# A change to a kernel

A Trainium2 kernel in raw Bass. Each change is traced through the code before it is run; then its result is given, and at the end why.

## The inputs

From the reference program:

~~~python
D_MODEL = 1024
BATCH = 1
SEQ = 256
DEPTH = 2
RMS_EPS = 1e-6
CONV_WIDTH = 4
N_BRANCH = 3
LRU_WIDTH = 1024
LRU_BLOCKS = 16
LRU_BLOCK_DIM = LRU_WIDTH // LRU_BLOCKS
LRU_C = 8.0
GDN_HEADS = 8
GDN_DK = 128
GDN_DV = 128
GDN_QK_WIDTH = GDN_HEADS * GDN_DK
GDN_V_WIDTH = GDN_HEADS * GDN_DV
GDN_CHUNK = 64
RWKV_HEADS = 16
RWKV_HD = 64
RWKV_WIDTH = RWKV_HEADS * RWKV_HD
RWKV_DECAY_RANK = 64
RWKV_ICLR_RANK = 64
RWKV_GATE_RANK = 128
RWKV_GN_EPS = 64e-5
RWKV_SIZES = (RWKV_WIDTH, RWKV_WIDTH, RWKV_WIDTH, RWKV_DECAY_RANK, RWKV_ICLR_RANK, RWKV_GATE_RANK)
RWKV_IN_WIDTH = sum(RWKV_SIZES)
RWKV_OFFSETS = tuple(sum(RWKV_SIZES[:i + 1]) for i in range(len(RWKV_SIZES) - 1))
IN_SIZES = (LRU_WIDTH, LRU_WIDTH, 2 * GDN_QK_WIDTH + GDN_V_WIDTH, GDN_V_WIDTH, GDN_HEADS, GDN_HEADS, RWKV_IN_WIDTH, N_BRANCH * D_MODEL)
IN_WIDTH = sum(IN_SIZES)
IN_OFFSETS = tuple(sum(IN_SIZES[:i + 1]) for i in range(len(IN_SIZES) - 1))
PEER_HEADS = 8
PEER_NKEYS = 128
~~~

The reference program's inputs, by name, type and shape:

~~~text
x: float32 [1, 256, 1024]
norm_mix_w: float32 [2, 1024]
norm_ffn_w: float32 [2, 1024]
final_norm_w: float32 [1024]
w_in: float32 [2, 1024, 12560]
lru_conv_w: float32 [2, 4, 1024]
lru_conv_b: float32 [2, 1024]
lru_w_a: float32 [2, 16, 64, 64]
lru_b_a: float32 [2, 1024]
lru_w_x: float32 [2, 16, 64, 64]
lru_b_x: float32 [2, 1024]
lru_lambda: float32 [2, 1024]
gdn_conv_w: float32 [2, 4, 3072]
gdn_a_log: float32 [2, 8]
gdn_dt_bias: float32 [2, 8]
gdn_norm_w: float32 [2, 128]
rwkv_mu: float32 [2, 3328]
rwkv_w0: float32 [2, 1024]
rwkv_w_up: float32 [2, 64, 1024]
rwkv_a0: float32 [2, 1024]
rwkv_a_up: float32 [2, 64, 1024]
rwkv_g_up: float32 [2, 128, 1024]
rwkv_k_k: float32 [2, 1024]
rwkv_k_a: float32 [2, 1024]
rwkv_r_k: float32 [2, 16, 64]
rwkv_lnx_w: float32 [2, 1024]
rwkv_lnx_b: float32 [2, 1024]
merge_b: float32 [2, 3072]
p_lru: float32 [2, 1024, 1024]
p_gdn: float32 [2, 1024, 1024]
p_rwkv: float32 [2, 1024, 1024]
w_out: float32 [2, 1024, 1024]
peer_wq: float32 [2, 1024, 2048]
peer_keys: float32 [2, 8, 2, 128, 128]
peer_u: float32 [2, 16384, 1024]
peer_v: float32 [2, 16384, 1024]
~~~

## The kernel

This version passes the check below. Parts that the changes do not touch are left out, as marked.

~~~python
import math
from contextlib import ExitStack
import concourse.bass as bass
from concourse import mybir
F32 = mybir.dt.float32
U32 = mybir.dt.uint32
F32R = mybir.dt.float32r
ALU = mybir.AluOpType
ACT = mybir.ActivationFunctionType
AX = mybir.AxisListType
P = 128
T = 256
D = 1024
KT = D // P
NB = T // P
# ... lines 16 to 20 left out
CH = 64
# ... lines 22 to 35 left out
        self.sem, self.book, self.name, self.looped, self.n = sem, book, name, looped, 0
# ... lines 37 to 42 left out
    def one(self, label=None):
        self.n += 1
        if label:
            self.book[self.name, label] = self.n
        return 1
# ... lines 48 to 52 left out
    def at(self, label, i=0):
        return (i + 1) * self.per() + self.index(label) if self.looped else self.index(label)
# ... lines 55 to 63 left out
def _program(nc, ctx, A, out, book):
# ... lines 65 to 81 left out
        at = sum(n for other, n in CONST_COLS[:[x for x, _ in CONST_COLS].index(name)])
# ... lines 83 to 88 left out
    after = const("after")
# ... lines 90 to 98 left out
        return nc.alloc_sbuf_tensor_at(name, [P, *shape], F32, offset=arena_at + 4 * at)
    x_parts = split_pair("x_parts", MIXER, 2, KT, T)
    w_parts = split_pair("w_parts", MIXER + 2 * KT * T, 2, 2, KT * P)
# ... lines 102 to 108 stand in the diff
    class Region:
        def __init__(self, at):
            self.at_ = at
# ... lines 112 to 123 left out
    xn = base(KT, T)
    PEER = base.at_
    ya, yb, yc = base(KT, T), base(KT, T), base(KT, T)
# ... lines 127 to 135 left out
    def rmsnorm(tag, w, dst, ahead=None):
        V, E, S, G = steps(tag + "_vec"), steps(tag + "_pe"), steps(tag + "_act"), steps(tag + "_pool")
        r = Region(BRANCH)
        sq, hw, rs, root = r(KT, T), r(KT, T), r(T), r(1)
# ... lines 140 to 142 left out
        with nc.Block() as block:
# ... lines 144 to 148 left out
            def _(v):
                for k in range(0, KT // 2, 2):
                    v.tensor_tensor(sq[:, k:k + 2], h[:, k:k + 2], h[:, k:k + 2], ALU.mult).then_inc(V.sem, V.one(f"sq{k}"))
# ... lines 152 to 159 left out
            def _(te):
                turn(te, banks[1], 3)
                for n, k in enumerate((0, 2, 4, 6)):
                    te.wait_ge(*((V.sem, V.at(f"sq{k}")) if k < KT // 2 else (S.sem, S.at(f"sq{k}"))))
# ... lines 164 to 169 left out
            def _(a):
                for k in range(KT // 2, KT, 2):
                    a.activation(sq[:, k:k + 2], h[:, k:k + 2], ACT.Square).then_inc(S.sem, S.one(f"sq{k}"))
                for k in range(KT):
                    a.activation(hw[:, k], h[:, k], ACT.Copy, scale=w[:, k:k + 1]).then_inc(S.sem, S.one("hw"))
# ... lines 175 to 185 left out
    def project(te, ps, slot, x=None, ks=range(KT)):
# ... lines 187 to 190 left out
    class Split:
# ... lines 192 to 194 left out
        def cols(self, half):
            return slice(half * KT * P // 2, (half + 1) * KT * P // 2)
        def round(self, a, raw, n, parity, halves=(0, 1)):
            for half in halves:
                a.wait_ge(self.used, 2 * n + half + 1)
                a.activation(f32r(w_parts[:, 0, parity, self.cols(half)]), raw[:, self.cols(half)], ACT.Copy).then_inc(self.high, 1)
        def rest(self, v, raw, n, parity, halves=(0, 1)):
            for half in halves:
                v.wait_ge(self.high, 2 * n + half + 1)
                v.tensor_tensor(f32r(w_parts[:, 1, parity, self.cols(half)]), raw[:, self.cols(half)],
                                w_parts[:, 0, parity, self.cols(half)], ALU.subtract).then_inc(self.low, 1)
        def free(self, sp, n):
            sp.wait_ge(self.low, 2 * n + 2)
        def project(self, te, ps, n, parity, part, x_parts=x_parts):
# ... lines 209 to 220 left out
        def skip(self, engine, sem, n, tiles, prime=0):
            engine.wait_ge(sem, prime + 2 * n)
            engine.sem_inc(sem, 2 * tiles)
    def softplus_exp(a, S, x, e, tag):
        a.activation(e, x, ACT.Abs).then_inc(S.sem, S.one())
        a.wait_ge(S.sem, S.now())
        a.activation(e, e, ACT.Exp, scale=-1.0).then_inc(S.sem, S.one(tag + "_e"))
# ... lines 228 to 245 left out
    class Lru:
# ... lines 247 to 255 left out
        def tensor(self, te, between):
            S, E = self.S, self.E
            te.wait_ge(self.pload, 32)
            for k in range(KT):
                if k >= 2:
                    te.wait_ge(S.sem, S.at(f"i{k - 2}"))
                te.matmul(banks[4 + k % 2][:, 0:T], self.wax[:, k, 0, :], yb[:, k, :], start=True, stop=True)\
                    .then_inc(E.sem, E.one(f"r{k}"))
                te.matmul(banks[6 + k % 2][:, 0:T], self.wax[:, k, 1, :], yb[:, k, :], start=True, stop=True)\
                    .then_inc(E.sem, E.one(f"i{k}"))
                between(k)
# ... lines 267 to 270 left out
        def scalar(self, a, tile, between):
            V, S, E, par, c, rr, aa, bb = self.V, self.S, self.E, self.par, self.c, self.rr, self.aa, self.bb
            for k in range(KT):
                a.wait_ge(E.sem, E.at(f"r{k}"))
                a.activation(rr[:, k, :], banks[4 + k % 2][:, 0:T], ACT.Sigmoid, bias=par[:, k, c["ba"]:c["ba"] + 1])\
                    .then_inc(S.sem, S.one(f"r{k}"))
                a.wait_ge(E.sem, E.at(f"i{k}"))
# ... lines 278 to 298 stand in the diff
        def vector_first(self, v):
            V, S, lam_n = self.V, self.S, self.small[0]
            v.wait_ge(self.pload, 32)
# ... lines 302 to 306 left out
        def vector(self, v, tile, between):
            V, S, rr, ii, aa, bb = self.V, self.S, self.rr, self.ii, self.aa, self.bb
            spl = self.small[4]
            for k in range(KT):
                v.wait_ge(S.sem, S.at(f"i{k}"))
# ... lines 312 to 334 stand in the diff
                    .then_inc(V.sem, V.one("scan"))
            v.wait_ge(V.sem, V.now())
            v.wait_ge(S.sem, S.at("gelu"))
            v.tensor_tensor(ya, ya, rr, ALU.mult).then_inc(V.sem, V.one("ya"))
# ... lines 339 to 341 left out
    def invert64_pe(te, E, S, V, G, i, NLM, T_, TT, X, bX, bY, bYT, fill, whole=False):
# ... lines 343 to 348 left out
        for lev in range(1, N_LEVELS):
# ... lines 350 to 353 left out
            blocks(bX, NLM[:, lev - 1], T_).then_inc(E.sem, E.one(f"{t}X"))
            fill(lev, 0)
            te.wait_ge(S.sem, S.at(f"{t}X", i))
# ... lines 357 to 359 left out
            if whole or lev < N_LEVELS - 1:
                blocks(bY, TT, X).then_inc(E.sem, E.one(f"{t}Y"))
            blocks(bYT, X, TT).then_inc(E.sem, E.one(f"{t}YT"))
            fill(lev, 1)
    def invert64_act(a, E, S, i, X, bX, fill):
        for lev in range(1, N_LEVELS):
            a.wait_ge(E.sem, E.at(f"inv{lev}X", i))
            a.activation(X, bX[:, 0:4 * CH].rearrange("p (m c) -> p m c", m=4), ACT.Copy).then_inc(S.sem, S.one(f"inv{lev}X"))
            fill(lev)
    def invert64_vec(v, E, V, i, T_, TT, bY, bYT, fill, whole=None):
# ... lines 370 to 394 left out
    def gdn_first_loads(sp, l):
        sp.dma_start(gdn_made.wab, A["gdn_ab"][l]).then_inc(gdn_params, 16)
# ... lines 397 to 428 left out
    def rwkv_phase(l):
        NI = KT
        VA, SA, EA = steps("rwA_vec", True), steps("rwA_act", True), steps("rwA_pe", True)
        V, S, E, G = steps("rwB_vec", True), steps("rwB_act", True), steps("rwB_pe", True), steps("rwB_pool", True)
        VF, SF, EF = steps("rwF_vec", True), steps("rwF_act", True), steps("rwF_pe", True)
        W = Split("rw")
        x_high, x_low = lsem("rw_x_high"), lsem("rw_x_low")
# ... lines 436 to 438 left out
        V0, S0, E0 = steps("rw0_vec"), steps("rw0_act"), steps("rw0_pe")
# ... lines 440 to 449 left out
        Z = r_(3, T)
        WA, SG = r_(T), r_(T)
        (kkr, sq, sg, cs, cm, Pm, Pp, Pi, rs, aa, kk, kf, kp, rk, nb, NBt, KH, bv, gt, y) = (r_(T) for _ in range(20))
# ... lines 453 to 457 left out
        T_, TT, X = r_(4, CH), r_(4, CH), r_(4, CH)
# ... lines 459 to 462 left out
        ends = r_(4)
# ... lines 464 to 467 left out
        b2, b3, b4, b5, b6, b7 = banks[2:8]
# ... lines 469 to 474 left out
        with nc.Block() as block:
# ... lines 476 to 511 left out
            def pe_piece(te, i, j, first=False):
                s, part = divmod(j, 4)
                if part == 0:
                    if s == 2:
                        te.wait_ge(VA.sem, VA.at("shift0", i))
                    elif not first:
                        te.wait_ge(*((SF.sem, SF.at("f0", i - 1)) if s == 0 else (VF.sem, VF.at("tap3", i - 1))))
                W.project(te, ps_in[s], tile("rkv"[s], i), parity("rkv"[s]), part)
# ... lines 520 to 525 left out
                te.wait_ge(VA.sem, VA.at("sq", i))
# ... lines 527 to 553 left out
                v.tensor_tensor(sq, kkr, kkr, ALU.mult).then_inc(VA.sem, VA.one("sq"))
# ... lines 555 to 600 left out
            def act_round(a, i, *whats, halves=(0, 1)):
                for what in whats:
                    s = "rkv".find(what)
                    a.wait_ge(loaded[s] if s >= 0 else loaded_f[int(what[1])], 16 * i + 16)
                    W.round(a, ring[:, s if s >= 0 else F_SLOT + int(what[1])], tile(what, i), parity(what), halves)
            def vec_rest(v, i, what, halves=(0, 1)):
                s = "rkv".find(what)
                W.rest(v, ring[:, s if s >= 0 else F_SLOT + int(what[1])], tile(what, i), parity(what), halves)
            def act_side(a, i, n):
# ... lines 610 to 615 left out
                elif n == 1:
                    a.activation(yb[:, i], f_bank[n], ACT.Identity, bias=lru_par[:, i, lc["cb"]:lc["cb"] + 1],
                                 scale=lru_par[:, i, lc["w3"]:lc["w3"] + 1]).then_inc(SF.sem, SF.one("f1"))
# ... lines 619 to 974 left out
            def _(v):
                for n, k in enumerate(range(0, KT, KT // 2)):
                    v.wait_ge(x_high, n + 1)
                    v.tensor_tensor(f32r(x_parts[:, 1, k:k + KT // 2]), xn[:, k:k + KT // 2], x_parts[:, 0, k:k + KT // 2], ALU.subtract)\
                        .then_inc(x_low, 1)
# ... lines 980 to 1028 left out
    def gdn_phase(l):
        NI = 4
        VA, SA, EA = steps("gdA_vec", True), steps("gdA_act", True), steps("gdA_pe")
        W = Split("gd")
        V, S, E, G = steps("gdB_vec", True), steps("gdB_act", True), steps("gdB_pe", True), steps("gdB_pool", True)
        VG, EG = steps("gdG_vec", True), steps("gdG_pe", True)
        V0, S0, E0 = steps("gd0_vec"), steps("gd0_act"), steps("gd0_pe")
# ... lines 1036 to 1038 left out
        par, nw, wab, rows = gdn_made.par, gdn_made.nw, gdn_made.wab, gdn_made.rows
        ab = r_(NB, 16)
# ... lines 1041 to 1043 left out
        Z = r_(8, T)
# ... lines 1045 to 1051 left out
        sq = Region(r_.at_)(4, T)
        NLM = r_(5, 4, CH)
        T_, TT, X = r_(4, CH), r_(4, CH), r_(4, CH)
# ... lines 1055 to 1057 left out
        O = r_(NB, 2, P)
        O4 = O.rearrange("p b h c -> p (b h) c")
        assert r_.at_ <= GDN_ROOM
        b2, b3, b4, b5, b6, b7 = banks[2:8]
        four = lambda b: b[:, :].rearrange("p (m c) -> p m c", m=4)
        qs = Z[:, 0:2].rearrange("p h (b c) -> p (h b) c", b=NB)
        ks = Z[:, 2:4].rearrange("p h (b c) -> p (h b) c", b=NB)
        bc4 = lambda x: x.unsqueeze(1).to_broadcast([P, 4, P])
        with nc.Block() as block:
            @block.sync
            def _(sp):
                for s in range(4, 8):
                    sp.wait_ge(EA.sem, EA.at(f"z{s - 4}"))
# ... lines 1071 to 1077 stand in the diff
                        tile_g(sp, l, i - 1, 3)
                    for n in range(3):
                        sp.wait_ge(EG.sem, EG.before(f"g{n}", i))
                        tile_g(sp, l, i, n)
                    for s in range(4, 8):
                        W.free(sp, 8 * i + s - 4)
# ... lines 1084 to 1086 left out
                for s in range(4):
                    W.free(sp, 8 * NI + s - 4)
# ... lines 1089 to 1094 left out
            def pe_piece(te, i, s, parts=range(4), first=False):
                for part in parts:
                    if part == 0:
                        if first:
                            te.wait_ge(loaded[s % 4], 16 * (s // 4) + 16)
                        if s >= 2:
                            te.wait_ge(VA.sem, VA.at(f"tap3_{s - 2}", i))
                        elif not first:
                            te.wait_ge(VG.sem, VG.at(f"g{s + 1}", i - 1))
                    if first:
                        mm = project(te, ps_a[s], s % 4, ks=range(2 * part, 2 * part + 2))
                        if part == 3:
                            mm.then_inc(EA.sem, EA.one(f"z{s}"))
                    else:
                        W.project(te, ps_a[s], 8 * i + s, s % 2, part)
            def act_round(a, i, s):
                a.wait_ge(loaded[s % 4], 32 * i + 16 * (s // 4) + 16)
                W.round(a, ring[:, s % 4], 8 * i + s, s % 2)
            def vec_rest(v, i, s):
                W.rest(v, ring[:, s % 4], 8 * i + s, s % 2)
            def pe_side(te, i, n, more):
# ... lines 1116 to 1126 left out
                project(te, ps_g[n], 4 + n, (ya, yc)[n // 2]).then_inc(EG.sem, EG.one(f"g{n}"))
# ... lines 1128 to 1131 left out
            def act_piece(a, i, s, first=False):
# ... lines 1133 to 1135 left out
                if first:
                    a.wait_ge(EA.sem, EA.at(f"z{s}"))
                else:
                    W.done(a, 8 * i + s)
                if s < 6:
                    w3 = par[:, 2 * i + s % 2, 4 * (s // 2) + 3:4 * (s // 2) + 4]
                    a.activation(Z[:, s, :], ps_a[s], ACT.Copy, scale=w3).then_inc(SA.sem, SA.one(f"z{s}"))
                else:
                    a.activation(Z[:, s, :], ps_a[s], ACT.Copy).then_inc(SA.sem, SA.one(f"z{s}"))
            def vec_piece(v, i, s):
# ... lines 1146 to 1148 left out
                for sh in (1, 2, 3):
# ... lines 1150 to 1152 left out
                    v.scalar_tensor_tensor(Z[:, s, sh:T], ps_a[s][:, 0:T - sh], par[:, 2 * i + s % 2, tap:tap + 1],
                                           Z[:, s, sh:T], ALU.mult, ALU.add).then_inc(VA.sem, VA.one(f"tap{sh}_{s}"))
            def pe_body(te, i, more):
# ... lines 1156 to 1167 left out
                te.wait_ge(V.sem, V.at("sq", i))
# ... lines 1169 to 1229 left out
                mm.then_inc(E.sem, E.one("S"))
# ... lines 1231 to 1233 left out
                te.wait_ge(S.sem, S.at("S", i))
# ... lines 1235 to 1250 left out
                for hh in range(2):
                    for b in range(NB):
# ... lines 1253 to 1259 left out
            def _(te):
                te.wait_ge(pload, 64)
                E.prime(te)
# ... lines 1263 to 1279 stand in the diff
                    pe_piece(te, 0, s, first=True)
                te.wait_ge(S0.sem, S0.at("erev"))
                te.wait_ge(lru.V.sem, lru.V.at("ya"))
# ... lines 1283 to 1285 left out
            def act_body(a, i, more):
                def fill(n):
                    if more and n < 7:
                        act_round(a, i + 1, n + 1)
                    if more:
                        act_piece(a, i + 1, n)
# ... lines 1292 to 1299 stand in the diff
                a.activation(Z[:, 0:6], Z[:, 0:6], ACT.Silu).then_inc(S.sem, S.one("silu"))
                a.activation(GZ, Z[:, 6:8], ACT.Silu).then_inc(S.sem, S.one("siluz"))
                a.wait_ge(V.sem, V.at("rs0", i))
                a.activation(rs, rs, ACT.Sqrt).then_inc(S.sem, S.one("rs"))
                a.wait_ge(V.sem, V.at("DT0", i))
                a.activation(DT, DT, ACT.Exp).then_inc(S.sem, S.one("DT"))
                a.activation(eg, four(b4), ACT.Exp).then_inc(S.sem, S.one("eg"))
                a.wait_ge(E.sem, E.at("vT", i))
                for q in range(4):
                    a.activation(Vt[:, q], four(b7)[:, q], ACT.Copy, scale=st[:, 1, q:q + 1]).then_inc(S.sem, S.one("Vt"))
                a.wait_ge(E.sem, E.at("kT", i))
                for q in range(4):
                    a.activation(Kt[:, q], four(b6)[:, q], ACT.Copy, scale=st[:, 3, q:q + 1]).then_inc(S.sem, S.one("Kt"))
# ... lines 1313 to 1315 left out
                invert64_act(a, E, S, i, X, b5, fill)
                a.wait_ge(E.sem, E.at("inv6X", i))
                a.activation(X[64:128], b5[64:128, 0:4 * CH].rearrange("p (m c) -> p m c", m=4), ACT.Copy).then_inc(S.sem, S.one("inv6X"))
# ... lines 1319 to 1322 left out
                a.wait_ge(E.sem, E.at("S", i))
                a.activation(St, two(b4), ACT.Copy).then_inc(S.sem, S.one("S"))
# ... lines 1325 to 1330 left out
                a.activation(O[:, 1], two(b2), ACT.Copy).then_inc(S.sem, S.one("O1"))
                a.wait_ge(V.sem, V.at("var", i))
                a.activation(va4, va4, ACT.Sqrt).then_inc(S.sem, S.one("sd"))
                S.end()
                if more:
                    SA.end()
# ... lines 1337 to 1343 stand in the diff
                        a.wait_ge(S0.sem, S0.at("ab"))
                        a.activation(GA[:, 1].rearrange("p (h b) -> p h b", b=NB), ab[:, :, 8:16].rearrange("p b h -> p h b"),
                                     ACT.Sigmoid).then_inc(S0.sem, S0.one("beta"))
                        a.wait_ge(V0.sem, V0.at("al"))
                        softplus_exp(a, S0, al, e0, "sp")
                    if k == KT + 1:
                        a.wait_ge(E0.sem, E0.at("gc"))
                        a.activation(GA[:, 2], b3[:, 0:16], ACT.Copy).then_inc(S0.sem, S0.one())
                        a.activation(GA[:, 3], b3[:, 16:32], ACT.Exp).then_inc(S0.sem, S0.one("erev"))
                a.wait_ge(pload, 64)
                a.activation(ea, rows[:, 0], ACT.Exp).then_inc(S0.sem, S0.one("ea"))
# ... lines 1355 to 1357 left out
                a.sem_inc(W.high, 16)
# ... lines 1359 to 1364 left out
            def vec_body(v, i, more):
                def fill(n):
                    if more and 0 < n < 7:
                        vec_rest(v, i + 1, n + 1)
# ... lines 1369 to 1372 left out
                VG.begin()
                V.begin()
                v.wait_ge(S.sem, S.before("Kt", i))
# ... lines 1376 to 1383 stand in the diff
                v.tensor_scalar(rs, b2[:, 0:8], EPS, None, ALU.add).then_inc(V.sem, V.one("rs0"))
                vec_side(v, i, 0)
                v.wait_ge(S.sem, S.at("rs", i))
                v.reciprocal(rs, rs).then_inc(V.sem, V.one())
                v.wait_ge(V.sem, V.now(i))
# ... lines 1389 to 1394 left out
                v.tensor_tensor(KN, ks, four(b2), ALU.mult).then_inc(V.sem, V.one("KN"))
# ... lines 1396 to 1440 left out
                v.tensor_reduce(va4, eg, AX.X, ALU.add).then_inc(V.sem, V.one())
# ... lines 1442 to 1448 left out
                v.scalar_tensor_tensor(yb[:, bass.ds(2 * i, 2)], b3[:, :].rearrange("p (h t) -> p h t", h=2), nw, GZ, ALU.mult, ALU.mult)\
# ... lines 1450 to 1452 left out
                VG.end()
                if more:
                    VA.end()
# ... lines 1456 to 1462 stand in the diff
                        v.wait_ge(S0.sem, S0.at("sp_e"))
                        v.wait_ge(V0.sem, V0.now())
                        softplus_log(v, V0, al, e0, z0, z1, m0, e0)
                        v.wait_ge(V0.sem, V0.now())
                        v.scalar_tensor_tensor(GA[:, 0].rearrange("p (h b) -> p h b", b=NB), m0, -1.0, ea, ALU.mult, ALU.mult)\
                            .then_inc(V0.sem, V0.one("g"))
                        v.wait_ge(S0.sem, S0.at("beta"))
# ... lines 1470 to 1475 left out
                lru.vector(v, lambda s: vec_piece(v, 0, s), between)
                VA.end()
                v.wait_ge(EA.sem, EA.at("z7"))
                v.sem_inc(W.low, 16)
# ... lines 1480 to 1498 left out
    def merge_phase(l):
        V, V2, S = steps("mg_vec"), steps("wo_vec"), steps("mg_act")
        E, V0 = steps("mg_pe"), steps("mg0_vec")
        y_high, y_low = lsem("mg_y_high"), lsem("mg_y_low")
        W = Split("mg")
# ... lines 1504 to 1508 left out
        with nc.Block() as block:
# ... lines 1510 to 1521 left out
            def _(te):
                te.sem_inc(W.used, W.PRIME)
                for s in range(PLAIN):
                    te.wait_ge(merge_loaded[s], 16)
                    project(te, banks[s][:, 0:T], s, yb).then_inc(E.sem, E.one(f"z{s}"))
# ... lines 1527 to 1540 left out
            def act_round(a, n):
                s = n + PLAIN
                a.wait_ge((merge_loaded if s < KT else merge_loaded_out)[s % 4], 16 * (s % KT // 4) + 16)
                W.round(a, ring[:, slot(n)], n, n % 2)
            def vec_rest(v, n):
                W.rest(v, ring[:, slot(n)], n, n % 2)
            @block.scalar
            def _(a):
                for n in range(2):
                    a.activation(f32r(x_parts[:, 0, some(n)]), yb[:, some(n)], ACT.Copy).then_inc(y_high, 1)
# ... lines 1551 to 1626 left out
        V, S, E = steps("tk_vec"), steps("tk_act"), steps("tk_pe")
# ... lines 1628 to 1793 left out
    def peer_gate_phase(l):
        NG = T // 4
        FIRST = 4
# ... lines 1797 to 1799 left out
        cols = lambda r: (oh2a, oh2a, oh2b, oh2b)[r % 4][:, 4 * (r % 2):4 * (r % 2) + 4]
# ... lines 1801 to 1805 left out
        with nc.Block() as block:
            @block.vector
            def _(v):
                def one_hots(i, r):
                    v.wait_ge(made, FIRST + 8 * i + r - 3)
                    v.tensor_tensor(cols(r), keys, of_tokens(slot2, i, r), ALU.is_equal).then_inc(cols_vec, 1)
# ... lines 1812 to 1850 left out
            def _(a_):
                def weigh(i, r):
                    a_.wait_ge(cols_vec, FIRST + 8 * i + r + 1)
                    for u in range(4):
                        a_.activation(cols(r)[:, u], cols(r)[:, u], ACT.Copy, scale=slotg[:, bass.ds(32 * i + 4 * r + u, 1)]).then_inc(cols_act, 1)
                def group(i, r):
                    if not last(i, r, 2):
                        weigh(i, r + 2)
                    a_.wait_ge(made, FIRST + 8 * i + r + 1)
                    a_.activation(GATES[:, 0:FIRST_EARLY, tokens(i, r)], by_key(r)[:, 0:FIRST_EARLY], ACT.Copy).then_inc(moved, 1)
                    if r % 4 == 3:
                        n = r // 4
                        a_.wait_ge(tile_done, FIRST + 2 * i + n + 1)
                        a_.activation(kept[:, bass.ds(2 * i + n, 1)], banks[4 + n][:, 0:T].unsqueeze(1), ACT.Gelu_apprx_tanh).then_inc(tile_out, 1)
                for x in (cols_act, moved, tile_out):
                    a_.sem_inc(x, FIRST)
                a_.wait_ge(made, FIRST)
                weigh(0, 0)
                weigh(0, 1)
                groups_of(a_, NG // 8, 1, 8, group)
                a_.wait_ge(moved, FIRST + NG)
                a_.wait_ge(tile_out, FIRST + KEPT)
# ... lines 1873 to 1881 left out
    def peer_expert_phase(l):
        FIRST = 4
        UJ = 4
# ... lines 1885 to 1891 stand in the diff
        ybanks = banks[4:8]
        y_out = arena[:, 0:4 * H].rearrange("p (n c) -> p n c", n=4)
        base = {"kept": 0, "early": NA, "new": NA + NE}
        column = {"kept": 0, "early": FIRST_EARLY, "new": KEPT}
        half = lambda n: slice(n * H, (n + 1) * H)
        ends = lambda a, r, ahead: isinstance(a, int) and a + r + ahead >= NU
        def of(a, r):
            return bass.ds(a + r, 1)
        first = lambda kind, a, r: kind == "kept" and isinstance(a, int) and a + r == 0
        NX = KT // UJ
        with nc.Block() as block:
            @block.sync
            def _(sp):
                def value(kind, a, r):
                    sp.wait_ge(v_low, FIRST + 2 * (base[kind] + a + r) - 2)
# ... lines 1907 to 1912 left out
                def new_step(a, r):
                    value("new", a, r)
                    if not ends(a, r, 2):
                        sp.wait_ge(u_low, FIRST + 2 * (a + r) + 2)
                        key(a, r + 2)
                groups_from(sp, NA // UJ - 1, UJ, kept_step)
                for r in range(UJ):
                    kept_step(NA - UJ, r)
                    if r % 2 == 0:
                        sp.wait_ge(gated, FIRST + NA - UJ)
                        key(0, r // 2)
                groups_of(sp, NE // UJ, UJ, UJ, lambda a, r: value("early", a, r))
# ... lines 1925 to 1927 left out
            def _(te):
                def product(ps, w_hi, w_lo, x_hi, x_lo, start, stop, **kw):
                    te.matmul(ps, f32r(w_hi), f32r(x_hi), start=start, stop=False, **kw)
                    te.matmul(ps, f32r(w_hi), f32r(x_lo), start=False, stop=False, **kw)
                    return te.matmul(ps, f32r(w_lo), f32r(x_hi), start=False, stop=stop, **kw)
                def with_u(a, r):
                    for k in range(KT):
# ... lines 1935 to 1941 stand in the diff
                    s, p = r % 2, base[kind] + a + r
                    te.wait_ge(a_low, FIRST + p + 1)
                    for dh in range(2):
                        te.wait_ge(v_low, FIRST + 2 * p + 1 + dh)
                        for b in range(NB):
                            tok = slice(b * P, (b + 1) * P)
                            mm = product(ybanks[2 * dh + b][:, :], act_high[:, s, tok], act_low[:, s, tok],
                                         v_hi[s][:, half(dh)], v_lo[s][:, half(dh)], first(kind, a, r), False, skip_group_check=True)
                        mm.then_inc(mixed, 1)
                def early_step(a, r):
                    if isinstance(a, int) and a + r == NE - 2:
                        te.wait_ge(x_low, KT)
                    if isinstance(a, int) and a + r >= NE - 2:
                        with_u(0, a + r - (NE - 2))
# ... lines 1956 to 1960 left out
                te.sem_inc(hidden, FIRST)
# ... lines 1962 to 1966 left out
                for dh in range(2):
                    te.wait_ge(out_vec, dh + 1)
                    te.wait_ge(out_act, dh + 1)
                    for d in range(KT // 2 * dh, KT // 2 * (dh + 1)):
# ... lines 1971 to 1973 left out
                        if d % 2:
                            mm.then_inc(turned, 1)
            @block.scalar
            def _(a_):
                def high_u(a, r):
                    a_.wait_ge(u_in[r % 2], 8 * a + 16 * (r // 2) + 16)
                    for n in range(2):
                        a_.wait_ge(hidden, FIRST + 2 * (a + r) + n - 1)
                        a_.activation(f32r(u_hi[:, half(n)]), u_raw[:, r % 2, half(n)], ACT.Copy).then_inc(u_high, 1)
                def high_v(kind, a, r, halves=range(2)):
                    p = base[kind] + a + r
                    a_.wait_ge(v_in[r % 2], 8 * (base[kind] + a) + 16 * (r // 2) + 16)
                    for n in halves:
                        a_.wait_ge(mixed, FIRST + 2 * p + n - 3)
                        a_.activation(f32r(v_hi[r % 2][:, half(n)]), v_raw[:, r % 2, half(n)], ACT.Copy).then_inc(v_high, 1)
                def high_act(kind, a, r):
                    p, s = base[kind] + a + r, r % 2
                    a_.wait_ge(mixed, FIRST + 2 * p - 2)
                    a_.activation(f32r(act_high[:, s]), act[s] if kind != "early" else GATES[:, of(FIRST_EARLY + a, r)].rearrange("p j t -> p (j t)"), ACT.Copy)\
                        .then_inc(a_high, 1)
                def kept_step(a, r):
                    at = 1 if first("kept", a, r) else 0
                    high_v("kept", a, r, range(at))
                    a_.wait_ge(gated, FIRST + a + r + 1)
                    high_act("kept", a, r)
                    high_v("kept", a, r, range(at, 2))
                def high_x(a, r):
                    a_.activation(f32r(xhigh[:, of(a, r)]), xf[:, of(a, r)], ACT.Copy).then_inc(x_high, 1)
# ... lines 2002 to 2005 left out
                def early_step(a, r):
                    high_act("early", a, r)
                    high_v("early", a, r)
# ... lines 2009 to 2017 stand in the diff
                    high_act("new", a, r)
                    high_v("new", a, r)
                for x in (u_high, v_high, gelu, a_high, x_high):
                    a_.sem_inc(x, FIRST)
                a_.wait_ge(mixed, FIRST)
                a_.wait_ge(hidden, FIRST)
                groups_from(a_, NA // UJ, UJ, kept_step)
                groups_from(a_, NX, UJ, split_step)
                for a in range(KT, NE, UJ):
                    for r in range(UJ):
                        early_step(a, r)
                groups_of(a_, NU // UJ, UJ, UJ, new_step)
                a_.wait_ge(gated, FIRST + NA + NU)
                for dh in range(2):
                    a_.wait_ge(mixed, FIRST + 2 * NK - 1 + dh)
                    a_.activation(y_out[:, 2 * dh + 1], ybanks[2 * dh + 1][:, :], ACT.Copy).then_inc(out_act, 1)
            @block.vector
            def _(v):
                def low_u(a, r):
                    for n in range(2):
                        v.wait_ge(u_high, FIRST + 2 * (a + r) + n + 1)
                        v.tensor_tensor(f32r(u_lo[:, half(n)]), u_raw[:, r % 2, half(n)], u_hi[:, half(n)], ALU.subtract).then_inc(u_low, 1)
                def low_v(kind, a, r, halves=range(2)):
                    for n in halves:
                        v.wait_ge(v_high, FIRST + 2 * (base[kind] + a + r) + n + 1)
                        v.tensor_tensor(f32r(v_lo[r % 2][:, half(n)]), v_raw[:, r % 2, half(n)], v_hi[r % 2][:, half(n)], ALU.subtract)\
                            .then_inc(v_low, 1)
                def low_act(kind, a, r):
                    s = r % 2
                    v.wait_ge(a_high, FIRST + base[kind] + a + r + 1)
                    v.tensor_tensor(f32r(act_low[:, s]), act[s] if kind != "early" else GATES[:, of(FIRST_EARLY + a, r)].rearrange("p j t -> p (j t)"),
                                    act_high[:, s], ALU.subtract).then_inc(a_low, 1)
                def kept_step(a, r):
                    v.wait_ge(a_low, FIRST + a + r - 1)
                    v.tensor_tensor(act[r % 2].unsqueeze(1), kept[:, of(a, r)], GATES[:, of(a, r)], ALU.mult).then_inc(gated, 1)
# ... lines 2053 to 2056 left out
                def low_x(a, r):
                    v.wait_ge(x_high, FIRST + a + r + 1)
                    v.tensor_tensor(f32r(xlow[:, of(a, r)]), xf[:, of(a, r)], xhigh[:, of(a, r)], ALU.subtract).then_inc(x_low, 1)
# ... lines 2060 to 2063 left out
                def early_step(a, r):
                    low_act("early", a, r)
                    low_v("early", a, r)
                    if isinstance(a, int) and a + r >= NE - 2:
                        low_u(0, a + r - (NE - 2))
                def new_step(a, r):
                    v.wait_ge(gelu, FIRST + a + r + 1)
                    v.tensor_tensor(act[r % 2].unsqueeze(1), act[r % 2].unsqueeze(1), GATES[:, of(KEPT + a, r)], ALU.mult).then_inc(gated, 1)
                    if not ends(a, r, 2):
# ... lines 2073 to 2085 stand in the diff
                    v.wait_ge(mixed, FIRST + 2 * NK - 1 + dh)
                    v.tensor_copy(y_out[:, 2 * dh], ybanks[2 * dh][:, :]).then_inc(out_vec, 1)
                for n, y in enumerate(banks[0:KT // 2]):
                    v.wait_ge(turned, n + 1)
                    v.tensor_tensor(h[:, 2 * n:2 * n + 2], h[:, 2 * n:2 * n + 2], y[:, :].rearrange("p (d t) -> p d t", d=2), ALU.add)\
                        .then_inc(added, 1)
                v.wait_ge(added, KT // 2)
    final = Steps(sem("final_out"), book, "final", False)
    with nc.Fori(0, L, hint_back_edge=True) as l:
        with nc.sbuf_tensor("zg", [P, 3, KT, T], F32) as zg, nc.sbuf_tensor("ring", [P, 8, KT * P], F32) as ring, \
                nc.sbuf_tensor("made_of_shapes64", [P, 9, CH], F32) as consts64:
            ident64, rmask64, lmask64 = consts64[:, 0], consts64[:, 1:3], consts64[:, 3:9]
            rmsnorm("mixnorm", norm_w[:, 2 * l], xn, lambda sp: rwkv_first_tiles(sp, l))
            rwkv_phase(l)
            gdn_phase(l)
            merge_phase(l)
        peer_at = -(-nc.sbuf_base // 32) * 32
        with nc.sbuf_tensor("peer_area", [P, 62 * 256], F32):
# ... lines 2104 to 2111 stand in the diff
            slot_cols = (slot1, slot2, slotg)
            ring = place("ring2", 19456, 8, KT * P)
            oh1, oh2a = place("onehot_rows", 19456, 16, NK), place("onehot_cols", 27648, 8, NK)
            v_parts = place("v_parts", 18432, 2, 2, KT * P)
            v_raw = place("v_raw", 34816, 2, KT * P)
            kept = place("kept", 43008, KEPT, T)
            u_raw, u_parts = place("u_raw", 43008, 2, KT * P), place("u_parts", 51200, 2, KT * P)
            act_high, act_low = place("act_high", 59392, 2, T), place("act_low", 61440, 2, T)
            oh2b = place("onehot_cols2", 59392, 8, NK)
            rmsnorm("ffnnorm", norm_w[:, 2 * l + 1], xf[:, :], lambda sp: query_first_loads(sp, l))
# ... lines 2122 to 2125 left out
    rmsnorm("outnorm", norm_w[:, 2 * L], xn)
    with nc.Block() as block:
        @block.sync
        def _(sp):
            sp.dma_start(out, xn).then_inc(final.sem, 16)
# ... lines 2131 to 2157 left out
    at = 0
# ... lines 2159 to 2219 left out
~~~

## The check

Each version is built for the chip and then run in the instruction-level simulator with its race detector on. The run must end, and the outputs must be finite and agree with the reference within bounds. A version can fail by a data race, a semaphore race, a deadlock, NaN or inf, wrong values, a read of memory that it has not written, or a refusal by the build. The simulator fills memory that was never written with NaN and refuses most reads of bytes that still belong to an earlier tile.

## Change 1, to the kernel above

~~~diff
--- before.py
+++ after.py
@@ -102,7 +102,7 @@
     f32r = lambda ap: ap.bitcast(F32R)
     banks = [ctx.enter_context(nc.psum_tensor(f"bank{i}", [P, 512], F32)) for i in range(8)]
     ex = [sem("ex_" + n) for n in ("u_high", "u_low", "v_high", "v_low", "hidden", "gelu", "gated", "a_high", "a_low", "mixed",
-                                   "added", "x_high", "x_low", "out_vec", "out_act", "turned")]
+                                   "added", "summed", "x_high", "x_low", "out_vec", "out_act", "turned")]
     u_in = [sem(f"ex_u_in{s}") for s in range(2)]
     v_in = [sem(f"ex_v_in{s}") for s in range(2)]
     expert_sems = ex + u_in + v_in
@@ -278,21 +278,21 @@
                 a.activation(self.ii[:, k, :], banks[6 + k % 2][:, 0:T], ACT.Sigmoid, bias=par[:, k, c["bx"]:c["bx"] + 1])\
                     .then_inc(S.sem, S.one(f"i{k}"))
                 between(k)
-            tile(0)
             between(KT)
             a.wait_ge(V.sem, V.at("nla"))
             a.activation(bb, rr, ACT.Tanh).then_inc(S.sem, S.one("tanh"))
+            tile(0)
+            a.activation(aa, rr, ACT.Exp, scale=-1.0).then_inc(S.sem, S.one("a"))
             tile(1)
-            a.activation(aa, rr, ACT.Exp, scale=-1.0).then_inc(S.sem, S.one("a"))
-            tile(2)
             a.wait_ge(S.sem, S.now())
             a.activation(rr, rr, ACT.Exp, scale=-2.0).then_inc(S.sem, S.one("a2"))
-            tile(3)
+            tile(2)
             between(KT + 1)
             a.wait_ge(V.sem, V.at("b2"))
             a.activation(bb, bb, ACT.Sqrt).then_inc(S.sem, S.one("b"))
+            tile(3)
+            a.activation(ya, ya, ACT.Gelu_apprx_tanh).then_inc(S.sem, S.one("gelu"))
             tile(4)
-            a.activation(ya, ya, ACT.Gelu_apprx_tanh).then_inc(S.sem, S.one("gelu"))
             tile(5)
             tile(6)
             tile(7)
@@ -312,23 +312,24 @@
                 v.tensor_scalar(rr[:, k, :], rr[:, k, :], spl[:, k:k + 1], LRU_C, ALU.mult, ALU.mult)\
                     .then_inc(V.sem, V.one("nla"))
                 between(k)
+            v.tensor_tensor(ii, ii, yb, ALU.mult).then_inc(V.sem, V.one("ix"))
+            between(KT)
             tile(0)
-            between(KT)
-            v.tensor_tensor(ii, ii, yb, ALU.mult).then_inc(V.sem, V.one("ix"))
             tile(1)
-            tile(2)
             v.wait_ge(S.sem, S.at("a2"))
             v.scalar_tensor_tensor(bb, rr, 1.0, bb, ALU.add, ALU.mult).then_inc(V.sem, V.one("b2"))
-            tile(3)
+            tile(2)
             v.wait_ge(S.sem, S.at("b"))
             v.wait_ge(V.sem, V.now())
             for n in range(2):
                 ks = slice(n * KT // 2, (n + 1) * KT // 2)
                 v.tensor_tensor(bb[:, ks], bb[:, ks], ii[:, ks], ALU.mult).then_inc(V.sem, V.one("bx"))
                 if n == 0:
+                    tile(3)
+            for k in range(KT):
+                if k == 1:
                     tile(4)
-            for k in range(KT):
-                if k == 2:
+                if k == 3:
                     tile(5)
                 v.wait_ge(V.sem, V.now())
                 v.tensor_tensor_scan(rr[:, k, :], aa[:, k, :], bb[:, k, :], 0.0, ALU.mult, ALU.add)\
@@ -1071,7 +1072,10 @@
                     tile_a(sp, l, 0, s)
                 for i in range(1, NI):
                     for s in range(4):
-                        W.free(sp, 8 * i + s - 4)
+                        if i == 1:
+                            sp.wait_ge(EA.sem, EA.at(f"z{s + 4}"))
+                        else:
+                            W.free(sp, 8 * i + s - 4)
                         tile_a(sp, l, i, s)
                     if i > 1:
                         sp.wait_ge(EG.sem, EG.before("g3", i - 1))
@@ -1263,17 +1267,14 @@
                 EG.prime(te)
                 te.sem_inc(W.used, W.PRIME + 16)
                 def between(k):
-                    if k in (1, 2):
-                        b = k - 1
-                        for kt in range(KT):
-                            mm = te.matmul(b2[:, 16 * b:16 * b + 16], xn[:, kt, b * P:(b + 1) * P], wab[:, kt], start=(kt == 0), stop=(kt == KT - 1))
-                        if b:
-                            mm.then_inc(E0.sem, E0.one("ab"))
-                    if k in (3, 4, 5, 6):
-                        pe_piece(te, 0, 0, range(k - 3, k - 2), first=True)
+                    if k == 1:
+                        for b in range(NB):
+                            for kt in range(KT):
+                                mm = te.matmul(b2[:, 16 * b:16 * b + 16], xn[:, kt, b * P:(b + 1) * P], wab[:, kt], start=(kt == 0), stop=(kt == KT - 1))
+                        mm.then_inc(E0.sem, E0.one("ab"))
                 lru.tensor(te, between)
-                for s in range(1, 8):
-                    if s == 4:
+                for s in range(8):
+                    if s == 3:
                         te.wait_ge(V0.sem, V0.at("g"))
                         te.matmul(b3[:, 0:16], upto, GA[:, 0], start=True, stop=True)
                         te.matmul(b3[:, 16:32], after, GA[:, 0], start=True, stop=True).then_inc(E0.sem, E0.one("gc"))
@@ -1292,8 +1293,6 @@
                 if more:
                     SA.begin()
                 S.begin()
-                if more:
-                    act_round(a, i + 1, 0)
                 a.wait_ge(SA.sem, SA.at("z7", i))
                 a.wait_ge(VA.sem, VA.at("tap3_5", i))
                 a.wait_ge(V.sem, V.before("y", i))
@@ -1337,7 +1336,7 @@
             @block.scalar
             def _(a):
                 def between(k):
-                    if k == 3:
+                    if k == 2:
                         a.wait_ge(E0.sem, E0.at("ab"))
                         a.activation(ab, b2[:, 0:32].rearrange("p (b j) -> p b j", b=NB), ACT.Copy).then_inc(S0.sem, S0.one("ab"))
                     if k == KT:
@@ -1376,8 +1375,6 @@
                 v.tensor_copy(st, GA[:, :, bass.ds(4 * i, 4)]).then_inc(V.sem, V.one("st"))
                 v.wait_ge(V.sem, V.now(i))
                 v.tensor_copy(GB, st[:, 0:2].unsqueeze(3).to_broadcast([P, 2, 4, P])).then_inc(V.sem, V.one("GB"))
-                if more:
-                    vec_rest(v, i + 1, 0)
                 v.wait_ge(S.sem, S.at("silu", i))
                 v.tensor_tensor(sq, Z[:, 0:4], Z[:, 0:4], ALU.mult).then_inc(V.sem, V.one("sq"))
                 v.wait_ge(E.sem, E.at("ss", i))
@@ -1456,7 +1453,7 @@
             @block.vector
             def _(v):
                 def between(k):
-                    if k == 3:
+                    if k == 2:
                         v.wait_ge(S0.sem, S0.at("ab"))
                         v.tensor_tensor(al, ab[:, :, 0:8].rearrange("p b h -> p h b"), rows[:, 1], ALU.add).then_inc(V0.sem, V0.one("al"))
                     if k == KT:
@@ -1885,7 +1882,7 @@
         NA, NE, NU = KEPT, EARLY, NK - KEPT - EARLY
         H = KT * P // 2
         u_high, u_low, v_high, v_low, hidden, gelu, gated, a_high, a_low, mixed = ex[:10]
-        added, x_high, x_low, out_vec, out_act, turned = ex[10:]
+        added, summed, x_high, x_low, out_vec, out_act, turned = ex[10:]
         u_hi, u_lo = u_parts[:, 0], u_parts[:, 1]
         v_hi, v_lo = [v_parts[:, s, 0] for s in range(2)], [v_parts[:, s, 1] for s in range(2)]
         act = (slot1, slot2)
@@ -1935,7 +1932,14 @@
                         if k % (KT // 2) == 0:
                             te.wait_ge(u_low, FIRST + 2 * (a + r) + 1 + k // (KT // 2))
                         cols = slice(k * P, (k + 1) * P)
-                        mm = product(banks[r % 4][:, 0:T], u_hi[:, cols], u_lo[:, cols], xhigh[:, k], xlow[:, k], k == 0, k == KT - 1)
+                        def rests(stop=False):
+                            return te.matmul(banks[r % 4][:, T:2 * T], f32r(u_lo[:, cols]), f32r(xhigh[:, k]), start=False, stop=stop)
+                        if k == KT - 1:
+                            rests()
+                        mm = te.matmul(banks[r % 4][:, :].rearrange("p (x t) -> p x t", x=2), f32r(u_hi[:, cols]), f32r(x_both[:, :, k]),
+                                       start=(k == 0), stop=(k == KT - 1))
+                        if k < KT - 1:
+                            mm = rests()
                         if (k + 1) % (KT // 2) == 0:
                             mm.then_inc(hidden, 1)
                 def with_v(kind, a, r):
@@ -2009,9 +2013,8 @@
                     if isinstance(a, int) and a + r >= NE - 2:
                         high_u(0, a + r - (NE - 2))
                 def new_step(a, r):
-                    a_.wait_ge(hidden, FIRST + 2 * (a + r) + 2)
-                    a_.wait_ge(a_low, FIRST + NA + NE + a + r - 1)
-                    a_.activation(act[r % 2], banks[r % 4][:, 0:T], ACT.Gelu_apprx_tanh).then_inc(gelu, 1)
+                    a_.wait_ge(summed, FIRST + a + r + 1)
+                    a_.activation(act[r % 2], act[r % 2], ACT.Gelu_apprx_tanh).then_inc(gelu, 1)
                     if not ends(a, r, 2):
                         high_u(a, r + 2)
                     a_.wait_ge(gated, FIRST + NA + a + r + 1)
@@ -2073,13 +2076,19 @@
                         low_u(a, r + 2)
                     low_act("new", a, r)
                     low_v("new", a, r)
-                for x in (u_low, v_low, gated, a_low):
+                    if not ends(a, r, 1):
+                        sums(a, r + 1)
+                def sums(a, r):
+                    v.wait_ge(hidden, FIRST + 2 * (a + r) + 2)
+                    v.tensor_reduce(act[r % 2], banks[r % 4][:, :].rearrange("p (x t) -> p t x", x=2), AX.X, ALU.add).then_inc(summed, 1)
+                for x in (u_low, v_low, gated, a_low, summed):
                     v.sem_inc(x, FIRST)
                 groups_from(v, NA // UJ, UJ, kept_step)
                 groups_from(v, NX, UJ, split_step)
                 for a in range(KT, NE, UJ):
                     for r in range(UJ):
                         early_step(a, r)
+                sums(0, 0)
                 groups_of(v, NU // UJ, UJ, UJ, new_step)
                 for dh in range(2):
                     v.wait_ge(gated, FIRST + NA + NU)
@@ -2104,8 +2113,9 @@
             def place(name, at, *shape):
                 assert at + 4 * math.prod(shape) <= 62 * 1024
                 return nc.alloc_sbuf_tensor_at(name, [P, *shape], F32, offset=peer_at + at)
-            xf, xlow = place("xf", 0, KT, T), place("xlow", 0, KT, T)
-            xhigh, u_ring = place("xhigh", 8192, KT, T), place("u_ring", 8192, 2, KT * P)
+            xf, x_both = place("xf", 0, KT, T), place("x_both", 0, 2, KT, T)
+            xlow, xhigh = x_both[:, 0], x_both[:, 1]
+            u_ring = place("u_ring", 8192, 2, KT * P)
             slots = place("slots", 16384, 2, T)
             slot1, slot2 = slots[:, 0], slots[:, 1]
             slotg = place("slot_gate", 18432, T)[:, :]
~~~

### Trace

1. Hunks in order, with what each one touches.
 - `ex` gains `"summed"`, and the later unpack `added, summed, ...` matches it.
 - LRU scalar: `tile(0..4)` move relative to tanh, a, a2, sqrt and gelu. Buffers: rr, aa, bb, ya.
 - LRU vector: `tile(0)`, `tile(2..5)` and `between(KT)` move. Buffers: ii, bb, rr.
 - GDN sync: for i == 1 the `W.free` becomes a wait on `EA z{s+4}`. Touches ring slots 0..3.
 - GDN PE opening: the `ab` matmuls all go at k == 1, tile 0 moves behind the LRU, and the `gc` matmuls go before s == 3. Banks b2, b3.
 - GDN `act_body`: `act_round(a, i + 1, 0)` is removed. Semaphore W.high.
 - GDN `between`: the `ab` steps go from k == 3 to k == 2 on scalar and vector.
 - GDN `vec_body`: `vec_rest(v, i + 1, 0)` is removed. Semaphore W.low.
 - Expert: `with_u` uses one 512-column matmul plus `rests`. `new_step` and `sums` add a tensor_reduce over banks 0..3.
 - Placement: `x_both` covers xlow and xhigh.

2. Semaphore list. The unpack from index 10 has seven names: added, summed, x_high, x_low, out_vec, out_act, turned. `ex` holds ten names and then those seven in the same order. The counts agree.

3. Placement. `x_both` at 0 with shape 2, KT, T covers 16384 bytes. Its first half is 0..8191 (the old xlow) and its second half is 8192..16383 (the old xhigh, still shared with `u_ring`). No address changes.

4. Expert product. For k = 0, does `rests` add onto stale columns T:2T? The main matmul is issued first with `start=(k == 0)` over all 512 columns. The bank's bits are cleared and both halves written, so `rests` at k = 0 accumulates onto x_hi·u_hi. At k = 7 `rests` comes before the main matmul, which carries stop and the `hidden` increment. Sequence x = 0 is u_hi·xlow, and x = 1 is u_hi·xhigh plus u_lo·xhigh. The sum over x gives the former three products. The output is 512 fp32, exactly one bank.

5. `sums` order. `sums(0, 0)` comes before `new_step`; in `new_step(a, r)` it runs last, for r + 1. It writes `act[(r+1)%2]`, whose previous user is step r − 1. That step's `high_act` read is closed by `low_act`'s `a_high` wait earlier on the vector queue.
 Is the vector's own read of `act` in `low_act` for step r − 1 finished? VectorE queues are strict FIFO, and a next operation begins only as the pipe empties; two further rounds of vector work stand between. The later gelu waits `summed >= FIRST + a + r + 1`, with FIRST primed by the vector, so gelu r sees r + 1 sums. It works in place on the same slot, and the vector multiply waits `gelu`.

6. Bank reuse. `with_u` for r + 4 writes bank r % 4 again. It waits `u_low`, and `low_u` for r + 4 is issued within `new_step(r + 2)`, after `sums(r)`. The reduction of r sits before gelu r, on which `new_step(r)` waits, so the read has finished by then.

7. LRU order on the PE. `pe_piece` for s >= 2 waits `VA tap3_{s-2}`. With `for s in range(8)`, s = 2 waits for the vector's `tile(0)`, which comes after `between(KT)`. That vector call needs scalar `sp_e` from the scalar's `between(KT)`, placed before any scalar tile. Then s == 3 waits `V0 g`, made in the vector's `between(KT)`. The scalar's `between(KT + 1)` needs `gc` after its `tile(2)`; the PE issues z2 and then gc. No cycle shows in these lines.

8. LRU data. `ix` is now issued right after the k loop and before `tile(0)`. It needs ii, for which the last trip waited `S i7`. The gelu of ya moves earlier, and the vector still waits `S gelu` before `ya`. The scalar writes bb (tanh) before a, and the vector's b2 waits a2, which is later on the scalar queue. The taps of moved tiles are guarded by lines left out in `vec_piece`.

9. The `ab` move. Both halves write b2 columns 0..31 within k == 1, and the increment is on the last matmul. The scalar reads at k == 2 after waiting `E0 ab`; the vector waits `S0 ab`. This ordering is complete.

10. Sync change at i = 1. Waiting `EA z{s+4}` shows that the PE finished reading ring slot s for tile s + 4 of trip 0. The other readers, round and rest, do not run on tiles 0..7, since `first=True` takes the unsplit `project`. The overwrite is ordered.

11. Rounds removed. Which tiles does the scalar still round? `fill(n)` has `if more and n < 7: act_round(a, i + 1, n + 1)`, so n = 0..6 gives s = 1..7. The removed line was s = 0, and no added line replaces it. The version before needs exactly two `high` increments per tile, because `rest` counts `2 * n + half + 1` with n = 8i + s. Eight rounds per trip came from the removed line plus seven fills; seven remain.

12. The vector matches. Its `fill` gives `vec_rest` for n + 1 = 2..7, the removed line was 0, and tile 1's call lies in lines left out. So `W.low` also loses two increments per trip.

13. First trip with numbers. `W.high` and `W.low` each start from `sem_inc(..., 16)`, for the eight unsplit tiles. In body i = 0 the first surviving round is tile 9, bringing high from 16 to 18. The vector's rest of tile 9 waits `high >= 2 * 9 + 0 + 1 = 19`. The scalar then runs `act_piece(a, 1, 0)`, which calls `W.done(a, 8)`, a wait on the PE's projection of tile 8. The body of `W.project` is left out, but its low half has no producer: no `rest` of tile 8 exists. If that projection waits for low, then low stays at 16, high at 18, and the PE, scalar and vector wait on each other.

14. Does the hang depend on the hidden wait? The sync tail is printed: `for s in range(4): W.free(sp, 8 * NI + s - 4)`, whose last call has n = 31 and waits `low >= 64`. The passing count is 16 + 3 trips × 16 = 64. After the change it is 16 + 3 × 14 = 58. Even a projection that skipped its wait would leave the sync queue waiting for 64.

15. Could lost data surface before the hang? Tile 8's halves of `w_parts` would be stale or belong to another tile, but `act_piece` and the rest counts block in the first looped body, before any output is written.

16. Weighing. The expert rewrite, the placement and the LRU reordering show no fault in the printed lines. The removal of tile 0's round and rest without replacement is certain on every schedule: the semaphore totals fall short by six. The forecast is a deadlock in `gdn_phase`, met at trip 0's preparation of trip 1.

Verdict before the run: it deadlocks (chance of passing: 5 in 100).

### Result

The version deadlocked.

~~~text
DeadlockException: Deadlock detected!
simulate(): machine quiescent with 40 timeline(s) still parked — deadlock:
  core 0 I-10855: parked on SemWait { wait: SyncWait { sync_type: semaphore, id: 207, ant_name: Some("gd_w_low"), wait_mode: sem_ge_imm, wait_value: Some(18), wait_reg: None }, receive_overhead_ns: 0 }
  core 0 I-10914: parked on SemWait { wait: SyncWait { sync_type: semaphore, id: 208, ant_name: Some("gd_w_used"), wait_mode: sem_ge_reg, wait_value: None, wait_reg: Some("Activation_tmp_4319") }, receive_overhead_ns: 4 }
  core 0 I-3282: parked on SemWait { wait: SyncWait { sync_type: semaphore, id: 207, ant_name: Some("gd_w_low"), wait_mode: sem_ge_reg, wait_value: None, wait_reg: Some("PE_tmp_3279") }, receive_overhead_ns: 29 }
  core 0 I-4862: parked on SemWait { wait: SyncWait { sync_type: semaphore, id: 206, ant_name: Some("gd_w_high"), wait_mode: sem_ge_reg, wait_value: None, wait_reg: Some("DVE_tmp_4859") }, receive_overhead_ns: 7 }
  core 0
~~~

## Trying a fix

Steps 11 to 14 found this. In the cut message `gd_w_low` 18 is an immediate: the sync queue's `W.free` of tile 8, 2 * 8 + 2. The PE's `gd_w_low`, VectorE's `gd_w_high` and Activation's `gd_w_used` waits are register-held. Both tile 0 calls must return.

~~~diff
--- before.py
+++ after.py
@@ -1294,4 +1294,6 @@
                     SA.begin()
                 S.begin()
+                if more:
+                    act_round(a, i + 1, 0)
                 a.wait_ge(SA.sem, SA.at("z7", i))
                 a.wait_ge(VA.sem, VA.at("tap3_5", i))
@@ -1376,4 +1378,6 @@
                 v.wait_ge(V.sem, V.now(i))
                 v.tensor_copy(GB, st[:, 0:2].unsqueeze(3).to_broadcast([P, 2, 4, P])).then_inc(V.sem, V.one("GB"))
+                if more:
+                    vec_rest(v, i + 1, 0)
                 v.wait_ge(S.sem, S.at("silu", i))
                 v.tensor_tensor(sq, Z[:, 0:4], Z[:, 0:4], ALU.mult).then_inc(V.sem, V.one("sq"))
~~~

Each looped trip again adds 16 to `W.high` and to `W.low`, so `W.low` reaches 64 for the sync tail. Tile 8 is loaded once `z4` of the first trip is counted, and that wait needs no rest, so no cycle arises. The calls stand where the passing kernel had them. What remains is a second fault hidden behind the deadlock: the new accumulation over half of a bank, or VectorE's reuse of `act` in `sums`. Chance of passing: 84 in 100.

The patched version passed the check.

The run confirms that the restored pair ends the deadlock (the patched version was not run on a chip), and no second fault appeared. It cures the fault and gives up only the change's removal of the pair from these places. Whether the pair could stand later, ahead of the first `fill`, depends on left-out lines. The forecast's "no cycle arises" also leaned on left-out lines, the body of `W.project` and most of `pe_body`; the run bears it out. The forecast's "Each looped trip again adds 16" holds only for the trips with `more`: three of the four trips add 16, and the last adds nothing.

## Why change 1 failed

The waits on `W.high` and `W.low` count two increments for every tile; the rule comes from the code. In the earlier kernel the removed lines supplied them for s = 0 of every trip after the first, and the scalar's `fill` did so for s = 1..7; VectorE's printed `fill` covers s = 2..7, and its call for s = 1 lies in left-out lines. On a chip the same counts are missing, so the queues would hang too (not run).

The trace in hindsight. Steps 11 to 14 decided it, and the counts 19, 64 and 58 hold. Step 5 has two loose phrases. For "a next operation begins only as the pipe empties", the Trainium skill's VectorE page adds that a next operation which is not held starts earlier. For "two further rounds of vector work": between `low_act` of r − 1 and the sum for r + 1 stand the rest of step r − 1 and step r up to that sum. The patched version keeps that code unchanged and passed, which settles nothing for the chip. Step 13 guessed at the unseen `W.project`; the message confirms that the PE is parked on low, but does not show whether the scalar stopped in a round or in `W.done`. Steps 8 and 12 also leaned on left-out lines.

To carry over. When a change removes a round and rest pair from a software pipeline whose waits count tiles cumulatively, check that every tile index still has its producer, and compare the increments per trip with the first wait that depends on them.
